# A change to a kernel

A Trainium2 kernel in raw Bass. Each change is traced through the code before it is run; then its result is given, and at the end why.

## The inputs

From the reference program:

~~~python
D_MODEL = 2048
BATCH = 1
SEQ = 256
DEPTH = 1
CHUNK = 64
HEAD_DIM = 64
N_HEADS_SWA = 16
N_KV_SWA = 4
N_HEADS_FOX = 16
WINDOW = 128
WINDOW_CHUNKS = WINDOW // CHUNK
Q_BLOCK = 128
ROPE_THETA = 10000.0
D_FF = 5632
CONV_W = 3
EPS = 1e-5
NEG_INF = -1e30
MIX_WIDTH = (N_HEADS_SWA + N_HEADS_FOX) * HEAD_DIM
SWA_Q = N_HEADS_SWA * HEAD_DIM
SWA_KV = N_KV_SWA * HEAD_DIM
FOX_W = N_HEADS_FOX * HEAD_DIM
IN_SPLITS = (SWA_Q, SWA_KV, SWA_KV, FOX_W, FOX_W, FOX_W, N_HEADS_FOX)
IN_WIDTH = SWA_Q + 2 * SWA_KV + 3 * FOX_W + N_HEADS_FOX
kernel_name = "hymba_swa_sink_fox_convffn"
_drawn_inputs = setup_inputs
def setup_inputs(seed: int = 0) -> dict:
    key = jax.random.key(seed)
    ks = jax.random.split(key, 14)
    f32 = jnp.float32
    x = jax.random.normal(ks[0], (BATCH, SEQ, D_MODEL), f32)
    norm_mix = 1.0 + 0.02 * jax.random.normal(ks[1], (DEPTH, D_MODEL), f32)
    w_in = jax.random.normal(ks[2], (DEPTH, D_MODEL, IN_WIDTH), f32) * D_MODEL ** -0.5
    sinks = 0.5 * jax.random.normal(ks[3], (DEPTH, N_HEADS_SWA), f32)
    b_f = jax.random.uniform(ks[4], (DEPTH, N_HEADS_FOX), f32, 1.0, 5.0)
    w_o = jax.random.normal(ks[5], (DEPTH, MIX_WIDTH, D_MODEL), f32) * MIX_WIDTH ** -0.5
    norm_ffn = 1.0 + 0.02 * jax.random.normal(ks[6], (DEPTH, D_MODEL), f32)
    w_up = jax.random.normal(ks[7], (DEPTH, D_MODEL, 2 * D_FF), f32) * D_MODEL ** -0.5
    conv_w = jax.random.normal(ks[8], (DEPTH, CONV_W, 2 * D_FF), f32) * CONV_W ** -0.5
    conv_b = 0.01 * jax.random.normal(ks[9], (DEPTH, 2 * D_FF), f32)
    w_down = jax.random.normal(ks[10], (DEPTH, D_FF, D_MODEL), f32) * D_FF ** -0.5
    norm_final = 1.0 + 0.02 * jax.random.normal(ks[11], (D_MODEL,), f32)
    return {"x": x, "norm_mix": norm_mix, "w_in": w_in, "sinks": sinks, "b_f": b_f,
            "w_o": w_o, "norm_ffn": norm_ffn, "w_up": w_up, "conv_w": conv_w,
            "conv_b": conv_b, "w_down": w_down, "norm_final": norm_final}
def setup_inputs(seed=0):
    import zlib
    import numpy as np
    out = dict(_drawn_inputs(seed))
    spreads = {}
    factors = {'norm_mix': 5.78, 'sinks': 8.0, 'norm_ffn': 3.85, 'conv_b': 8.0, 'norm_final': 2.909}
    for name, (base, spread) in spreads.items():
        noise = np.random.default_rng([zlib.crc32(name.encode()), seed]).standard_normal(out[name].shape)
        drawn = base * np.exp(spread * noise) if base else spread * noise
        out[name] = __import__('jax').numpy.asarray(drawn.astype(out[name].dtype))
    for name, factor in factors.items():
        out[name] = (out[name] * factor).astype(out[name].dtype)
    return out
~~~

## The kernel

This version passes the check below. Parts that the changes do not touch are left out, as marked.

~~~python
import numpy as np
import concourse.bass as bass
from concourse import mybir
from contextlib import ExitStack
F32 = mybir.dt.float32
R32 = mybir.dt.float32r
ALU = mybir.AluOpType
ACT = mybir.ActivationFunctionType
AX = mybir.AxisListType
P = 128
D = 2048
S = 256
KB = D // P
MT = S // P
HD = 64
NKV = 4
NH = 16
F = 5632
FB = F // P
EPS = 1e-5
QSCALE = HD ** -0.5
COL_QA, COL_KA, COL_VA = 0, 1024, 1280
COL_QF, COL_KF, COL_VF, COL_F = 1536, 2560, 3584, 4608
RING = 4
WARM = 8
WARM_AGAIN = (6, 3)
LEAD = 3
TILE = 1024
VA_COLS = 256 + NH
# ... lines 30 to 36 stand in the diff
T_KA = 4
T_QUAD = 8
QUAD_TILES = 16
T_WO = T_QUAD + QUADS * QUAD_TILES
PAIRS = KB // 2
# ... lines 42 to 63 left out
class Steps:
    def __init__(self, eng, sem):
        self.eng, self.sem, self.base, self.k, self.i, self.per = eng, sem, 0, 0, 0, 0
# ... lines 67 to 72 left out
    def done(self, ins):
        ins.then_inc(self.sem, 1)
        self.k += 1
    def wait(self):
        self.eng.wait_ge(self.sem, self.i * self.per + (self.base + self.k))
# ... lines 78 to 84 left out
def program(nc, x, norm_mix, w_in, sinks, b_f, w_o, norm_ffn, w_up, conv_w, conv_b, w_down, norm_final,
            ident_c, tri_c, mask_b_c, cos_c, sin_c, out):
    ctx = ExitStack()
    with ctx:
        sbuf = Sbuf(nc)
        sb = sbuf.place
        def ps(name, shape):
            return ctx.enter_context(nc.psum_tensor(name, shape, F32))
        def sem(name):
            return ctx.enter_context(nc.semaphore(name))
# ... lines 95 to 99 left out
        act_split = sb("act_split", [P, 2, KB, S], R32)
        act_hi, act_lo = act_split[:, 0], act_split[:, 1]
        ident = sb("ident", [P, P])
        ones = sb("ones", [P, P])
        cst = sb("cst", [P, 384])
        r2b = sb("r2b", [P, S])
# ... lines 106 to 111 left out
        mix_hi = sb("mix_hi", [P, KB, S], R32)
        mix_lo = sb("mix_lo", [P, KB, S], R32)
        va = sb("va", [P, 3, S])
        kta = sb("kta", [P, NKV, S])
        kq = sb("kq", [P, S])
        qa = sb("qa", [P, 2, S])
        kf = sb("kf", [P, 2, S])
        qf = sb("qf", [P, 2, S])
        vf = sb("vf", [P, MT, S])
        prob = sb("prob", [P, 3072])
        prob_t = sb("prob_t", [P, 2560])
        cos_r = sb("cos_r", [P, S])
        sin_r = sb("sin_r", [P, S])
        swap = sb("swap", [P, 2, S])
        rope_a = sb("rope_a", [P, 2, S])
        r1b = sb("r1b", [P, S])
        mask_b = sb("mask_b", [P, P])
        fg = sb("fg", [P, 8, MT, NH])
# ... lines 130 to 132 left out
        fcum = sb("fcum", [P, MT, NH])
# ... lines 134 to 142 left out
        rope_b = sb("rope_b", [P, 2, S])
        diag = sb("diag", [P, MT, P])
        tri_f = sb("tri_f", [P, S])
        tri = sb("tri", [P, S], R32)
# ... lines 147 to 156 left out
        ysq = sb("ysq", [P, MT, 512])
        sbuf.cursor = top
        diag2 = sb("diag2", [P, MT, P])
        assert sbuf.cursor <= nc.sbuf_usable_end
        sbuf.cursor = act_at
# ... lines 162 to 176 stand in the diff
        d_id, d_nrm, d_cnv, d_cst, d_tab, d_gf, d_out = (sem(n) for n in (
            "d_id", "d_nrm", "d_cnv", "d_cst", "d_tab", "d_gf", "d_out"))
        hi_done, lo_done, mm_done = sem("hi_done"), sem("lo_done"), sem("mm_done")
# ... lines 180 to 186 stand in the diff
        f_abs, f_ln, nlf_s, fcum_ps, fcum_s, nft_ps, nft_s, nft_out, bias_s = (sem(n) for n in (
            "f_abs", "f_ln", "nlf_s", "fcum_ps", "fcum_s", "nft_ps", "nft_s", "nft_out",
            "bias_s"))
        tri_s, kta_s, swap_s, krope_s, nsink_s, quad_s, fq_s = (sem(n) for n in (
            "tri_s", "kta_s", "swap_s", "krope_s", "nsink_s", "quad_s", "fq_s"))
        va_s, never_s, sa_s, sf_s, maxa_s, expa_s, read_s, negmax_s, exp_s, proba_s, prob_s = (sem(n) for n in (
            "va_s", "never_s", "sa_s", "sf_s", "maxa_s", "expa_s", "read_s", "negmax_s", "exp_s", "proba_s", "prob_s"))
        pt_ps, pt_s, pv_s, mixhi_s, mixlo_s = (sem(n) for n in ("pt_ps", "pt_s", "pv_s", "mixhi_s", "mixlo_s"))
        y_s, yt_ps, yhi_s, ylo_s, ysq_s, y2_tot, y2_root, r2_s, diag2_s, r2_ps, r2b_s = (sem(n) for n in (
            "y_s", "yt_ps", "yhi_s", "ylo_s", "ysq_s", "y2_tot", "y2_root", "r2_s", "diag2_s", "r2_ps", "r2b_s"))
        pad_s, upr_s, u_s, c0_s, conv_s, silu_s, gated_s, ghi_s, glo_s = (sem(n) for n in (
            "pad_s", "upr_s", "u_s", "c0_s", "conv_s", "silu_s", "gated_s", "ghi_s", "glo_s"))
        z_s, zsq_s, z_tot, z_root, z_rms, fin_a, fin_d, part_s, last_s = (sem(n) for n in (
# ... lines 200 to 212 left out
        rows = flat[:, D:D + 5 * P].rearrange("p (j n) -> p j n", j=5)
# ... lines 214 to 222 left out
        r1c = small[:, 6:8]
# ... lines 224 to 288 left out
        def _(pool):
            pool.memset(ones[:], 1.0).then_inc(ones_s, 1)
            for j in range(3):
                pool.dma_start(rows[0:2 * FB, 1 + j], conv_w[0, j].rearrange("(b p) -> b p", p=P)).then_inc(d_cnv, 16)
            pool.dma_start(rows[0:2 * FB, 4], conv_b.rearrange("a (b p) -> (a b) p", p=P)).then_inc(d_cnv, 16)
            for dst, src in ((nsink[:, 0], sinks[0].partition_broadcast(P)), (nsink[:, 1], sinks[0].partition_broadcast(P)), (bf_b[:], b_f[0].partition_broadcast(P))):
                pool.dma_start(dst, src).then_inc(d_cst, 16)
# ... lines 296 to 298 left out
            pool.wait_ge(evac_a, 1)
# ... lines 300 to 303 left out
            def copy_group_a(j):
                pool.tensor_copy(kq[:], kta[:, bass.ds(j, 1), :].rearrange("p a n -> p (a n)"))
                pool.tensor_copy(vq, va[:, :, bass.ds(j * HD, HD)])
                pool.tensor_copy(nsq[:].rearrange("p h g e -> p g e h"),
                                 nsink[:, :, bass.ds(j * 4, 4)].rearrange("p g (e h) -> p g e h", h=2)).then_inc(quad_s, 1)
            copy_group_a(0)
            pool.tensor_copy(fq[:], fcum[:, :, 0:4]).then_inc(fq_s, 1)
# ... lines 311 to 317 left out
            for n in range(4):
# ... lines 319 to 322 left out
                pool.tensor_tensor(kb[:, :, 2 * P:384], kb[:, :, 2 * P:384], mask, ALU.add).then_inc(bias_s, 1)
            with pool.Fori(1, QUADS) as j:
                pool.wait_ge(mixlo_s, j * 2)
                copy_group_a(j)
                pool.tensor_copy(fq[:], fcum[:, :, bass.ds(j * 4, 4)]).then_inc(fq_s, 1)
            pool.wait_ge(mm_done, T_DOWN)
            pool.dma_start(gfin[:], norm_final.partition_broadcast(P)).then_inc(d_gf, 16)
        @block.scalar
        def _(act):
            act.dma_start(ident[:], ident_c).then_inc(d_id, 16)
            act.dma_start(rows[KB:2 * KB, 0], norm_ffn.rearrange("a (b p) -> (a b) p", p=P)).then_inc(d_nrm, 16)
            st = Steps(act, act_step)
            def split_hi(t, slot):
                act.wait_ge(d_w[slot], (t - slot) * (16 // RING) + 32)
                if not (isinstance(t, int) and t < RING):
                    act.wait_ge(mm_done, t - (RING - 1))
# ... lines 339 to 345 stand in the diff
                act.activation(act_hi[:, c], x_banks[c // 2][:, (c % 2) * S:(c % 2 + 1) * S], ACT.Copy,
# ... lines 347 to 357 stand in the diff
            split_hi(3, 3)
            act.wait_ge(d_x[3], 32)
            for m in range(MT):
                if m > 0:
                    st.wait()
                st.done(act.activation(flat[:, 0:D], nat[:, m, :], ACT.Square, accum_out=ss1[:, m:m + 1]))
                split_hi(4 + m, m)
            act.wait_ge(pad_s, 1)
            st.wait()
            act.activation(root1, ss1, ACT.Sqrt, bias=eps, scale=1.0 / D).then_inc(rms1_root, 1)
            split_hi(6, 2)
            for s in range(4):
                split_hi(T_KA + s + LEAD, (s + LEAD) % RING)
# ... lines 371 to 378 stand in the diff
                    act.activation(va[0:64, 1], va[64:128, 0], ACT.Copy).then_inc(va_s, 1)
                    act.activation(va[64:128, 1], va[0:64, 2], ACT.Copy).then_inc(va_s, 1)
                    act.wait_ge(f_abs, 1)
                    st.done(act.activation(fg[:, 2], fg[:, 1], ACT.Exp, scale=-1.0))
                    st.wait()
                    act.activation(fg[:, 3], fg[:, 2], ACT.Ln, bias=1.0).then_inc(f_ln, 1)
                if s == 2:
                    act.wait_ge(rms1_ps, 1)
# ... lines 387 to 396 stand in the diff
                            act.activation(kta[h * 64:h * 64 + 64, e::2, :], rope_b[e * 64:e * 64 + 64],
                                           ACT.Copy).then_inc(kta_s, 1)
            def attention(s, q):
                if s == SOFTMAX:
                    act.wait_ge(maxa_s, q + 1)
# ... lines 402 to 405 left out
                if s in ACT_EXP:
                    p = ACT_EXP[s]
                    act.wait_ge(negmax_s, q * 2 + (p + 1))
                    for t, (c0, c1) in enumerate(((0, 128), (128, 384))):
                        for h in range(2):
                            pr = prob_f[:, p, h, c0:c1]
# ... lines 412 to 414 left out
                if s == TURN_A:
                    act.wait_ge(pt_ps, q * 3 + 1)
                    act.activation(prob_t[:, 0:1024].rearrange("p (h n) -> p h n", h=2), tr_ps[:], ACT.Copy).then_inc(pt_s, 1)
                if s in TURN:
                    p = TURN[s]
# ... lines 420 to 449 stand in the diff
            def y_squares(n):
                if n > 0:
                    act.wait_ge(ysq_s, MT * n)
                for m in range(MT):
                    act.wait_ge(y_s, 2 * n + m + 1)
                    act.activation(ysq[:, m], nat[:, m, n * 512:(n + 1) * 512], ACT.Square,
                                   accum_out=ss2[:, m, n:n + 1]).then_inc(ysq_s, 1)
            def y_hi(n):
                for b in range(4):
# ... lines 459 to 461 left out
                    act.activation(act_hi[:, k], yt_banks[b // 2][:, (b % 2) * S:(b % 2 + 1) * S], ACT.Copy,
                                   scale=g2[:, k:k + 1]).then_inc(yhi_s, 1)
# ... lines 464 to 470 left out
            def up_step(i, first):
                for s in range(UP_TILES):
                    for t in [LEAD] if first and s == 0 else UP_SPLITS[s]:
                        split_hi(i * UP_TILES + (T_UP + t), t % RING)
                    if first and s == 0:
                        y_hi(GROUPS - 1)
                    if first and s == 1:
                        act.wait_ge(y2_tot, 1)
# ... lines 479 to 485 stand in the diff
                        for b in range(2):
                            act.activation(up_r[:, b], up_banks[v][b][:, S:2 * S], ACT.Copy).then_inc(upr_s, 1)
                        split_hi(i * UP_TILES + (T_UP + s + RING), s % RING)
                        for b in range(2):
                            act.wait_ge(u_s, i * 4 + (2 * v + b + 1))
                            act.activation(conv_o[:, v, b], ub[:, v, b, 2:S + 2], ACT.Identity,
                                           scale=tap(2, i * 2 + (b + v * FB)), bias=tap(3, i * 2 + (b + v * FB))).then_inc(c0_s, 1)
# ... lines 493 to 497 left out
                    if s == 7:
                        for b in range(2):
                            act.wait_ge(gated_s, i * 2 + (b + 1))
                            act.activation(g_hi[:, bass.ds(i * 2 + b, 1), :].rearrange("p a n -> p (a n)"), silu[:, b],
                                           ACT.Copy).then_inc(ghi_s, 1)
# ... lines 503 to 521 left out
            for m in range(MT):
# ... lines 523 to 525 left out
                act.activation(root3[:, m:m + 1], ss3[:, m, 3:4], ACT.Sqrt, bias=part3[:, m:m + 1],
                               scale=1.0 / D).then_inc(z_root, 1)
                act.wait_ge(z_rms, m + 4)
                act.activation(nat[:, m, 0:OUT_CUTS[1]], nat[:, m, 0:OUT_CUTS[1]], ACT.Copy,
                               scale=r3[:, m:m + 1]).then_inc(fin_a, 1)
# ... lines 531 to 533 left out
        def _(dve):
            st = Steps(dve, dve_step)
# ... lines 536 to 542 left out
            dve.wait_ge(cst_c, 1)
            for c in range(KB):
                dve.wait_ge(xhi, c // 2 * 2 + 2)
                dve.scalar_tensor_tensor(act_lo[:, c], x_banks[c // 2][:, (c % 2) * S:(c % 2 + 1) * S], g1[:, c:c + 1],
                                         act_hi[:, c].bitcast(F32), ALU.mult, ALU.subtract).then_inc(xlo, 1)
# ... lines 548 to 551 left out
            dve.tensor_scalar(nsink[:], nsink[:], -1.0, None, ALU.mult).then_inc(nsink_s, 1)
# ... lines 553 to 555 left out
            dve.reciprocal(r1c, root1).then_inc(rms1_done, 1)
            dve.wait_ge(rms1_done, 1)
            dve.wait_ge(d_id, 16)
            for m in range(MT):
                dve.tensor_scalar(diag[:, m], ident[:], r1c[:, m:m + 1], None, ALU.mult).then_inc(diag_done, 1)
# ... lines 561 to 579 stand in the diff
                    st.done(dve.tensor_scalar(fg[:, 4], fg[:, 0], 0.0, None, ALU.min))
                    dve.wait_ge(f_ln, 1)
                    st.wait()
                    st.done(dve.tensor_tensor(fg[:, 5], fg[:, 3], fg[:, 4], ALU.subtract))
                    st.wait()
                    dve.tensor_copy(nlf_hi[:], fg[:, 5]).then_inc(nlf_s, 1)
                    dve.wait_ge(nlf_s, 1)
                    dve.tensor_tensor(nlf_lo[:], fg[:, 5], nlf_hi[:].bitcast(F32), ALU.subtract).then_inc(nlf_s, 1)
                if s == 2:
                    dve.wait_ge(r1b_done, 1)
                    st.done(dve.tensor_tensor(cos_r[:], cos_t[:], r1b[:], ALU.mult))
# ... lines 591 to 601 stand in the diff
                    dve.wait_ge(sa_s, q + 1)
                    nsv = nsq[:].rearrange("p h g e -> p (h g e)")
                    st.done(dve.tensor_reduce(stat_a[:, 0], sc_a, AX.X, ALU.max, negate=True))
                    st.wait()
                    st.done(dve.tensor_tensor(stat_a[:, 0], stat_a[:, 0], nsv, ALU.min))
                    st.wait()
                    dve.tensor_tensor(stat_a[:, 2], stat_a[:, 0], nsv, ALU.subtract).then_inc(maxa_s, 1)
                for p in range(2) if s == SOFTMAX else ():
                    dve.wait_ge(fq_s, q + 1)
                    dve.wait_ge(bias_s, 4)
                    dve.wait_ge(sf_s, q * 2 + (p + 1))
                    bias = key_bias[:, bass.ds(q * 4, 4), :]
                    for t, (c0, c1) in enumerate(((0, 128), (128, 384))):
                        for h in range(2):
                            i = 2 * p + h
                            ins = dve.scalar_tensor_tensor(prob_f[:, p, h, c0:c1], fox_banks[p][h][:, c0:c1],
                                                           fq[:, t, i:i + 1], bias[:, i, c0:c1], ALU.add, ALU.add)
                    ins.then_inc(read_s, 1)
                    dve.wait_ge(read_s, q * 2 + (p + 1))
# ... lines 621 to 624 left out
                if s == DVE_NORM_A:
                    dve.wait_ge(expa_s, q + 1)
                    st.done(dve.tensor_tensor(stat_a[:, 1], stat_a[:, 1], stat_a[:, 3], ALU.add))
                    st.wait()
                    st.done(dve.reciprocal(stat_a[:, 4], stat_a[:, 1]))
                    st.wait()
                    dve.tensor_tensor(prob_a, prob_a, stat_a[:, 4].unsqueeze(2).broadcast_to([P, 8, P]),
                                      ALU.mult).then_inc(proba_s, 1)
                if s in DVE_NORM:
                    p = DVE_NORM[s]
                    dve.wait_ge(exp_s, q * 2 + (p + 1))
                    st.done(dve.reciprocal(stat_f[:, p, 2], stat_f[:, p, 1]))
                    st.wait()
                    for t, (c0, c1) in enumerate(((0, 128), (128, 384))):
                        pr = prob_f[:, p, :, c0:c1]
                        ins = dve.tensor_tensor(pr, pr, stat_f[:, p, 2, 2 * t:2 * t + 2].unsqueeze(2).broadcast_to([P, 2, c1 - c0]),
# ... lines 641 to 667 stand in the diff
                        dve.wait_ge(nft_s, 1)
                        never = sc_ps[0:64, :, 0:256].rearrange("p h (e n) -> p h e n", e=2)[:, :, :, 64:128]
                        dve.memset(never, -1e30).then_inc(never_s, 1)
                    attention(s, j)
            quad(0, False)
            with dve.Fori(1, QUADS) as j:
                st.loop(j, 1, QUAD_STEPS)
                quad(j, True)
                st.end(QUADS)
            def make_y(n):
                for m in range(MT):
                    cols = nat[:, m, n * 512:(n + 1) * 512]
                    dve.tensor_tensor(cols, wo_banks[n % 2][m], cols, ALU.add).then_inc(y_s, 1)
# ... lines 681 to 688 left out
            for s, (n, pair) in enumerate(WO_ORDER):
                split_lo(T_WO + s + LEAD, (s + LEAD) % RING)
                attention(s + NEXT, QUADS - 1)
                if s in WO_LAST:
                    dve.wait_ge(mm_done, T_WO + s + 1)
# ... lines 694 to 696 left out
            def up_step(i, first):
                if not first:
                    st.loop(i, 1, UP_DVE_STEPS)
                for s in range(UP_TILES):
                    for t in [LEAD] if first and s == 0 else UP_SPLITS[s]:
                        split_lo(i * UP_TILES + (T_UP + t), t % RING)
                    if first and s == 0:
                        y_lo(GROUPS - 1)
                        dve.wait_ge(ysq_s, MT * GROUPS)
                        dve.tensor_reduce(tot2, ss2, AX.X, ALU.add).then_inc(y2_tot, 1)
                    if first and s == 1:
                        st.done(dve.memset(ub[:, :, :, 0:2], 0.0))
                        st.wait()
# ... lines 710 to 712 left out
                        for m in range(MT):
                            dve.tensor_scalar(diag2[:, m], ident[:], r2c[:, m:m + 1], None, ALU.mult).then_inc(diag2_s, 1)
                    if s in (3, 7):
# ... lines 716 to 719 left out
                        st.wait()
                        if first and v == 0:
                            dve.wait_ge(r2b_s, 1)
                        for b in range(2):
                            dve.tensor_tensor(ub[:, v, b, 2:S + 2], up_r[:, b], r2b[:], ALU.mult).then_inc(u_s, 1)
# ... lines 725 to 735 left out
                    if s == 7:
# ... lines 737 to 740 left out
                        for b in range(2):
                            dve.wait_ge(ghi_s, i * 2 + (b + 1))
                            ins = dve.tensor_tensor(g_lo[:, bass.ds(i * 2 + b, 1), :].rearrange("p a n -> p (a n)"),
# ... lines 744 to 752 left out
            def make_z(n, tiles):
                bank = sc_ps if n % 2 == 0 else tr_ps
                for m in tiles:
                    dve.tensor_tensor(nat[:, m, n * 512:(n + 1) * 512], bank[:, m],
                                      nat[:, m, n * 512:(n + 1) * 512], ALU.add).then_inc(z_s, 1)
            def gain(n):
                dve.wait_ge(zsq_s, n + 1)
                for m in range(MT):
                    ins = dve.tensor_tensor(nat[:, m, n * 512:(n + 1) * 512], nat[:, m, n * 512:(n + 1) * 512],
                                            gfin[:, n * 512:(n + 1) * 512], ALU.mult)
                ins.then_inc(z_rms, 1)
            for t in range(GROUPS * DOWN_TILES):
# ... lines 765 to 767 left out
                if kt == DOWN_TILES - 1 and n < 3:
                    dve.wait_ge(mm_done, T_DOWN + t + 1)
# ... lines 770 to 774 left out
                if kt == 5 and n == 3:
                    dve.tensor_reduce(small[:, 26:28], ss3[:, :, 0:3], AX.X, ALU.add).then_inc(z_tot, 1)
                    dve.wait_ge(z_tot, 1)
                    dve.tensor_scalar(part3, small[:, 26:28], 1.0 / D, EPS, ALU.mult, ALU.add).then_inc(part_s, 1)
            for m in range(MT):
# ... lines 780 to 786 left out
                st.wait()
                for c0, c1 in zip(OUT_CUTS[1:3], OUT_CUTS[2:4]):
                    dve.tensor_scalar(nat[:, m, c0:c1], nat[:, m, c0:c1], r3[:, m:m + 1], None, ALU.mult).then_inc(fin_d, 1)
                dve.wait_ge(zsq_s, 4 + m)
                dve.tensor_scalar(nat[:, m, 3 * 512:D], z_gain[:, m], r3[:, m:m + 1], None, ALU.mult).then_inc(fin_d, 1)
        @block.tensor
        def _(pe):
# ... lines 794 to 799 left out
            def turn_x_pair(pr):
                pe.wait_ge(d_x[pr // 2], 32)
                if pr == 7:
                    pe.wait_ge(cst_c, 1)
                for b in range(2):
                    for m in range(MT):
                        o = b * S + m * P
                        c = 2 * pr + b
                        ins = pe.transpose(x_banks[pr][:, o:o + P], nat[:, m, c * P:(c + 1) * P], ident[:])
                ins.then_inc(x_t, 1)
            for pr in range(4):
# ... lines 811 to 830 stand in the diff
                wh, wl = narrow(hi, slot), narrow(lo, slot)
                for c in range(4):
                    for m in range(MT):
                        k = 4 * kt + c
                        if c == 3 and m == 1 and kt == PE_SCORES % 4:
                            scores_ready()
                        ins = mm3(bank[:, m * S:(m + 1) * S], act_hi[:, k, m * P:(m + 1) * P],
                                  act_lo[:, k, m * P:(m + 1) * P], wh[:, c], wl[:, c],
                                  start=first and c == 0 and m == 0)
                ins.then_inc(mm_done, 1)
            for kt in range(4):
                pe.wait_ge(lo_done, kt + 1)
                wh, wl = with_gates(hi, kt), with_gates(lo, kt)
# ... lines 844 to 858 stand in the diff
                    for m in range(MT):
                        ins = pe.matmul(sc_ps[:, 0, m * P:(m + 1) * P], ones[:], diag[:, m], start=True, stop=True)
                    ins.then_inc(rms1_ps, 1)
                if kt == 3:
                    pe.wait_ge(nlf_s, 2)
                    pe.wait_ge(tri_s, 1)
                    for m in range(MT):
# ... lines 866 to 878 stand in the diff
                    pe.wait_ge(mixlo_s, j * 2)
                else:
                    pe.wait_ge(never_s, 1)
                    pe.wait_ge(cst_c, 2)
            def scores_a():
                for g, chunks, keys in ((0, (0, 3), (0, 128)), (1, (1, 2), (0, 64))):
                    for p in range(2):
                        for c in range(2):
                            for h in range(2):
                                half, c0 = slice(h * HD, (h + 1) * HD), g * 256 + p * P
                                n = 64 if chunks[c] == 0 else P
                                ins = pe.matmul(sc_ps[c * 64:c * 64 + 64, h, c0:c0 + n],
                                                qa[half, p, chunks[c] * 64:chunks[c] * 64 + 64],
                                                kq[half, keys[c]:keys[c] + n], start=g == 0 and p == 0, stop=True,
                                                skip_group_check=True)
                ins.then_inc(sa_s, 1)
            def scores_fox(p):
                for c0, q0, n in ((0, 0, 128), (128, 128, 256)):
                    for c in range(2):
                        for h in range(2):
                            half = slice(h * HD, (h + 1) * HD)
                            ins = pe.matmul(fox_banks[p][h][c * 64:c * 64 + 64, c0:c0 + n],
                                            qf[half, p, q0 + c * 64:q0 + c * 64 + 64], kf[half, p, 0:n], start=c0 == 0,
                                            stop=True, skip_group_check=True)
                ins.then_inc(sf_s, 1)
            def values_a(q):
                pe.wait_ge(pt_s, q * 3 + 1)
                for v, c0, c1, moving in ((0, 0, 2, lambda h: turned_a[:, h, :, :, 0:64]),
# ... lines 907 to 913 stand in the diff
                pe.wait_ge(pt_s, q * 3 + 3)
                pe.wait_ge(evac_a, q + 2)
                for p in range(2):
# ... lines 917 to 923 stand in the diff
            def attention(s, q):
                if s == TURN_A:
                    pe.wait_ge(proba_s, q + 1)
                    for i in range(8):
                        ins = pe.transpose(tr_ps[:, i // 4, i % 4 * P:(i % 4 + 1) * P], prob_a[:, i], ident[:])
                    ins.then_inc(pt_ps, 1)
                if s in TURN:
                    p = TURN[s]
                    pe.wait_ge(prob_s, q * 2 + (p + 1))
                    pe.wait_ge(pt_s, q * 3 + (p + 1))
# ... lines 934 to 939 left out
                    values_fox(q)
            def quad(j, attend):
                for s in range(QUAD_TILES):
                    n, kt = divmod(s, 4)
                    if kt == 0:
# ... lines 945 to 968 stand in the diff
                        for n, c0, c1 in ((0, 0, S), (1, P, S)):
                            ins = pe.matmul(sc_ps[0:NH, 1, c0:c1], fg[:, 5, n], tri_f[:, 0:c1 - c0], start=n == 0,
                                            stop=n == 1, skip_group_check=True)
                        ins.then_inc(nft_ps, 1)
# ... lines 973 to 979 stand in the diff
                        scores_fox(0)
                        scores_fox(1)
            quad(0, False)
            with pe.Fori(1, QUADS) as j:
# ... lines 984 to 995 left out
            for s, (n, pair) in enumerate(WO_ORDER):
                if s == WO_FIRST[0]:
                    pe.wait_ge(expa_s, QUADS)
                if s == WO_FIRST[1]:
                    pe.wait_ge(evac_d, 3 * QUADS + 1)
                    pe.wait_ge(evac_a, QUADS + 1)
# ... lines 1002 to 1008 left out
                wh, wl = wide(hi, s % RING), wide(lo, s % RING)
# ... lines 1010 to 1014 left out
                ins.then_inc(mm_done, 1)
# ... lines 1016 to 1020 left out
            def up_step(i, first):
                for s in range(UP_TILES):
                    v, kt = divmod(s, 4)
                    if kt == 0:
                        if first:
                            if v == 1:
                                pe.wait_ge(y_s, MT * GROUPS)
# ... lines 1028 to 1032 left out
                    wh, wl = narrow(hi, kt), narrow(lo, kt)
                    for c in range(4):
                        for b in range(2):
                            k = 4 * kt + c
                            pe.matmul(up_banks[v][b].rearrange("p (a n) -> p a n", a=2), wh[:, c, b * P:(b + 1) * P],
                                      act_split[:, :, k, :], start=k == 0, stop=False, skip_group_check=True)
                            ins = pe.matmul(up_banks[v][b][:, 0:S], wl[:, c, b * P:(b + 1) * P], act_hi[:, k],
                                            start=False, stop=True, skip_group_check=True)
                    ins.then_inc(mm_done, 1)
                    if first and s == 0:
                        turn_y(GROUPS - 1)
# ... lines 1044 to 1050 stand in the diff
                up_step(i, False)
            def down(n, kt, tiles):
                bank = sc_ps if n % 2 == 0 else tr_ps
                slot = (n * DOWN_TILES + kt) % RING
                wh, wl = wide(hi, slot), wide(lo, slot)
# ... lines 1056 to 1061 left out
            for n in range(GROUPS):
                for kt in range(DOWN_TILES - (LAST if n == 3 else 0)):
# ... lines 1064 to 1068 left out
                    down(n, kt, range(MT)).then_inc(mm_done, 1)
# ... lines 1070 to 1075 left out
def constants():
# ... lines 1077 to 1080 left out
    tri = np.triu(np.ones((P, P), np.float32))
    q, k = np.arange(P)[:, None], np.arange(S)[None, :]
    def mask(valid):
        both = np.concatenate([valid(q, k[:, :P]), valid(q + P, k)], axis=1)
# ... lines 1085 to 1104 left out
~~~

## The check

Each version is built for the chip and then run in the instruction-level simulator with its race detector on. The run must end, and the outputs must be finite and agree with the reference within bounds. A version can fail by a data race, a semaphore race, a deadlock, NaN or inf, wrong values, a read of memory that it has not written, or a refusal by the build. The simulator fills memory that was never written with NaN and refuses most reads of bytes that still belong to an earlier tile.

## Change 1, to the kernel above

~~~diff
--- before.py
+++ after.py
@@ -30,7 +30,7 @@
 SLOT = 4 * VA_COLS
 QUADS = 4
 UP_STEPS = FB // 2
-QUAD_STEPS = 7
+QUAD_STEPS = 8
 UP_DVE_STEPS = 8
 GROUPS = D // 512
 DOWN_TILES = FB // 2
@@ -162,15 +162,14 @@
         gfin = sb("gfin", [P, D])
         sq_out = sb("sq_out", [P, MT, 512])
         z_gain = sb("z_gain", [P, MT, 512])
-        acc = [ps(f"acc{i}", [P, 512]) for i in range(3)]
+        pj = ps("pj", [P, 4, 512])
         sc_ps = ps("sc_ps", [P, 2, 512])
         tr_ps = ps("tr_ps", [P, 2, 512])
-        pv_ps = ps("pv_ps", [P, 512])
-        x_banks = [acc[0][:], acc[2][:], acc[1][:], sc_ps[:, 0], sc_ps[:, 1], tr_ps[:, 0], tr_ps[:, 1], pv_ps[:]]
-        wo_banks = [(sc_ps[:, 0], sc_ps[:, 1]), (acc[0][:], acc[1][:])]
-        yt_banks = (acc[2][:], pv_ps[:])
-        fox_banks = [(tr_ps[:, 0], tr_ps[:, 1]), (acc[2][:], pv_ps[:])]
-        up_banks = [[tr_ps[:, 0], tr_ps[:, 1]], [acc[1][:], acc[2][:]]]
+        x_banks = [pj[:, 0], pj[:, 1], pj[:, 2], sc_ps[:, 0], sc_ps[:, 1], tr_ps[:, 0], tr_ps[:, 1], pj[:, 3]]
+        wo_banks = [(sc_ps[:, 0], sc_ps[:, 1]), (pj[:, 1], pj[:, 2])]
+        yt_banks = (pj[:, 3], pj[:, 0])
+        fox_banks = [(tr_ps[:, 0], tr_ps[:, 1]), (pj[:, 3], pj[:, 0])]
+        up_banks = [[tr_ps[:, 0], tr_ps[:, 1]], [pj[:, 0], pj[:, 1]]]
         d_w = [sem(f"d_w{i}") for i in range(RING)]
         d_x = [sem(f"d_x{i}") for i in range(4)]
         d_bias = [sem(f"d_bias{i}") for i in range(4)]
@@ -180,7 +179,7 @@
         act_step, dve_step, pool_step = sem("act_step"), sem("dve_step"), sem("pool_step")
         cst_t, cst_c = sem("cst_t"), sem("cst_c")
         x_t, xhi, xlo = sem("x_t"), sem("xhi"), sem("xlo")
-        evac_d, evac_a = sem("evac_d"), sem("evac_a")
+        half_s, kq_s, evac_d, evac_a = sem("half_s"), sem("kq_s"), sem("evac_d"), sem("evac_a")
         ones_s = sem("ones_s")
         rms1_root, rms1_done, diag_done, rms1_ps, r1b_done = (sem(n) for n in (
             "rms1_root", "rms1_done", "diag_done", "rms1_ps", "r1b_done"))
@@ -339,7 +338,7 @@
                 n = SLOT if isinstance(t, int) and t < T_KA else TILE
                 act.activation(hi[:, slot, 0:n], raw[:, slot, 0:n], ACT.Copy).then_inc(hi_done, 1)
             act.wait_ge(cst_t, 1)
-            act.activation(cst[:, 0:2 * KB], pv_ps[:, 0:2 * KB], ACT.Copy).then_inc(cst_c, 1)
+            act.activation(cst[:, 0:2 * KB], pj[:, 3, 0:2 * KB], ACT.Copy).then_inc(cst_c, 1)
             act.wait_ge(cst_c, 1)
             for c in range(KB):
                 act.wait_ge(x_t, c // 2 + 1)
@@ -347,11 +346,14 @@
                                scale=g1[:, c:c + 1]).then_inc(xhi, 1)
                 if c in X_THEN:
                     split_hi(X_THEN.index(c), X_THEN.index(c))
-            def rope_swap(bank, scale):
+            def rope_swap(scale):
+                part = rope_a[:].rearrange("p a n -> p (a n)")
                 for o in range(0, P, 32):
                     i = o ^ 32
-                    ins = act.activation(swap[o:o + 32].rearrange("p a n -> p (a n)"), bank[i:i + 32, :], ACT.Copy, scale=scale)
+                    ins = act.activation(swap[o:o + 32].rearrange("p a n -> p (a n)"), part[i:i + 32], ACT.Copy, scale=scale)
                 ins.then_inc(swap_s, 1)
+            def cross_half(pair, dst):
+                act.activation(dst[:], pj[:, 2 * pair:2 * pair + 2, S:2 * S], ACT.Copy).then_inc(half_s, 1)
             def values(bank, dst):
                 act.activation(dst[:, 0], bank[:, 0:S], ACT.Copy, scale=r1c[:, 0:1])
                 act.activation(dst[:, 1], bank[:, S:2 * S], ACT.Copy, scale=r1c[:, 1:2]).then_inc(evac_a, 1)
@@ -371,8 +373,8 @@
                 if s == 0:
                     act.wait_ge(rms1_done, 1)
                     act.wait_ge(mm_done, 4)
-                    for m, bank in enumerate((acc[0], acc[2])):
-                        ins = act.activation(va[:, 2 * m], bank[:, 0:256], ACT.Copy, scale=r1c[:, m:m + 1])
+                    for m in range(MT):
+                        ins = act.activation(va[:, 2 * m], pj[:, m, 0:256], ACT.Copy, scale=r1c[:, m:m + 1])
                     ins.then_inc(evac_a, 1)
                 if s == 1:
                     act.wait_ge(evac_a, 1)
@@ -387,10 +389,12 @@
                     act.activation(r1b[:], sc_ps[:, 0, 0:S], ACT.Copy).then_inc(r1b_done, 1)
                 if s == 3:
                     act.wait_ge(mm_done, T_KA + 4)
-                    rope_swap(acc[1], 1.0)
+                    cross_half(1, rope_a)
                     act.wait_ge(fcum_ps, 1)
-                    act.activation(fcum[:].rearrange("p a n -> p (a n)"), pv_ps[:, 0:MT * NH], ACT.Copy,
+                    act.activation(fcum[:].rearrange("p a n -> p (a n)"), tr_ps[:, 0, 0:MT * NH], ACT.Copy,
                                    scale=-1.0).then_inc(fcum_s, 1)
+                    act.wait_ge(evac_d, 1)
+                    rope_swap(1.0)
                     act.wait_ge(krope_s, 1)
                     for h in range(2):
                         for e in range(2):
@@ -420,30 +424,41 @@
                     act.wait_ge(pt_ps, q * 3 + (p + 2))
                     act.activation(turned_f[:, p], tr_ps[:, :, 0:384], ACT.Copy).then_inc(pt_s, 1)
                 if s == EVACUATE:
-                    for n, (chunk, bank) in enumerate(((0, pv_ps), (8, acc[2]))):
+                    for n, chunk in enumerate((0, 8)):
                         act.wait_ge(pv_s, q * 2 + (n + 1))
-                        act.activation(mix_hi[:, bass.ds(q * 2 + chunk, 2), :].rearrange("p a n -> p (a n)"), bank[:],
+                        act.activation(mix_hi[:, bass.ds(q * 2 + chunk, 2), :].rearrange("p a n -> p (a n)"), tr_ps[:, n],
                                        ACT.Copy).then_inc(mixhi_s, 1)
             def quad(j, attend):
                 for s in range(QUAD_TILES):
+                    if s in (8, 12):
+                        act.wait_ge(mm_done, j * QUAD_TILES + (T_QUAD + s))
+                        if attend:
+                            act.wait_ge(sf_s, j * 2)
+                        if s == 8:
+                            cross_half(1, kf)
+                        else:
+                            cross_half(0, qf)
                     split_hi(j * QUAD_TILES + (T_QUAD + s + LEAD), (s + LEAD) % RING)
                     if s == 4:
                         act.wait_ge(mm_done, j * QUAD_TILES + (T_QUAD + 4))
                         act.wait_ge(krope_s, j + 1)
-                        rope_swap(acc[0], QSCALE)
+                        cross_half(0, rope_a)
+                    if s == 6:
+                        act.wait_ge(evac_d, j * 3 + 2)
+                        rope_swap(QSCALE)
                     if attend:
                         attention(s + NEXT, j - 1)
                     elif s == 1:
                         act.wait_ge(nft_ps, 1)
                         act.activation(nft[:], sc_ps[0:NH, 1, 0:S], ACT.Copy).then_inc(nft_s, 1)
                         act.wait_ge(cst_t, 2)
-                        act.activation(cst[:, 2 * KB:384], pv_ps[:, 128:480], ACT.Copy).then_inc(cst_c, 1)
+                        act.activation(cst[:, 2 * KB:384], tr_ps[:, 1, 128:480], ACT.Copy).then_inc(cst_c, 1)
                     elif s == 3:
                         act.activation(small[:, 24:25], eps, ACT.Exp)
                     attention(s, j)
                     if s == 15:
                         act.wait_ge(mm_done, j * QUAD_TILES + (T_QUAD + 16))
-                        values(acc[1], vf)
+                        values(pj[:, 2], vf)
             quad(0, False)
             with act.Fori(1, QUADS) as j:
                 quad(j, True)
@@ -479,7 +494,7 @@
                         act.activation(root2, tot2, ACT.Sqrt, bias=eps, scale=1.0 / D).then_inc(y2_root, 1)
                     if first and s == 3:
                         act.wait_ge(r2_ps, 1)
-                        act.activation(r2b[:], acc[0][:, 0:S], ACT.Copy).then_inc(r2b_s, 1)
+                        act.activation(r2b[:], pj[:, 2, 0:S], ACT.Copy).then_inc(r2b_s, 1)
                     if s in (3, 7):
                         v = s // 4
                         act.wait_ge(mm_done, i * UP_TILES + (T_UP + s + 1))
@@ -561,19 +576,22 @@
             split_lo(6, 2)
             dve.wait_ge(d_tab, 64)
             dve.tensor_copy(tri[:], tri_f[:]).then_inc(tri_s, 1)
-            def rope(bank, scale, tmp):
-                dve.scalar_tensor_tensor(tmp[:], bank[:].rearrange("p (a n) -> p a n", a=2), scale,
-                                         cos_r[:].unsqueeze(1).broadcast_to([P, 2, S]), ALU.mult, ALU.mult).then_inc(evac_d, 1)
-            def rope_rest(dst, tmp):
+            def join_halves(pair, dst, n):
+                dve.wait_ge(half_s, n)
+                dve.tensor_tensor(dst[:], dst[:], pj[:, 2 * pair:2 * pair + 2, 0:S], ALU.add).then_inc(evac_d, 1)
+                dve.wait_ge(evac_d, n)
+            def rope(dst, scale):
+                st.done(dve.scalar_tensor_tensor(rope_a[:], rope_a[:], scale,
+                                                 cos_r[:].unsqueeze(1).broadcast_to([P, 2, S]), ALU.mult, ALU.mult))
                 st.done(dve.tensor_tensor(swap[:], swap[:], sin_r[:].unsqueeze(1).broadcast_to([P, 2, S]), ALU.mult))
                 st.wait()
-                return dve.tensor_tensor(dst[:], tmp[:], swap[:], ALU.add)
+                return dve.tensor_tensor(dst[:], rope_a[:], swap[:], ALU.add)
             for s in range(4):
                 split_lo(T_KA + s + LEAD, (s + LEAD) % RING)
                 if s == 1:
                     dve.wait_ge(evac_a, 1)
-                    for m, bank in enumerate((acc[0], acc[2])):
-                        st.done(dve.scalar_tensor_tensor(fg[:, 0, m], bank[:, 256:VA_COLS], r1c[:, m:m + 1],
+                    for m in range(MT):
+                        st.done(dve.scalar_tensor_tensor(fg[:, 0, m], pj[:, m, 256:VA_COLS], r1c[:, m:m + 1],
                                                          bf_b[:], ALU.mult, ALU.add))
                     st.wait()
                     dve.scalar_tensor_tensor(fg[:, 1], fg[:, 0], -1.0, fg[:, 0], ALU.mult, ALU.max).then_inc(f_abs, 1)
@@ -591,11 +609,9 @@
                     st.done(dve.tensor_tensor(sin_r[:], sin_t[:], r1b[:], ALU.mult))
                     st.wait()
                 if s == 3:
-                    dve.wait_ge(mm_done, T_KA + 4)
+                    join_halves(1, rope_a, 1)
                     dve.wait_ge(swap_s, 1)
-                    rope(acc[1], 1.0, rope_a)
-                    dve.wait_ge(evac_d, 1)
-                    rope_rest(rope_b, rope_a).then_inc(krope_s, 1)
+                    rope(rope_b, 1.0).then_inc(krope_s, 1)
             def attention(s, q):
                 if s == SOFTMAX:
                     dve.wait_ge(quad_s, q + 1)
@@ -641,27 +657,24 @@
                                                 ALU.mult)
                     ins.then_inc(prob_s, 1)
                 if s == EVACUATE:
-                    for n, (chunk, bank) in enumerate(((0, pv_ps), (8, acc[2]))):
+                    for n, chunk in enumerate((0, 8)):
                         dve.wait_ge(mixhi_s, q * 2 + (n + 1))
                         mh = mix_hi[:, bass.ds(q * 2 + chunk, 2), :].rearrange("p a n -> p (a n)").bitcast(F32)
-                        dve.tensor_tensor(mix_lo[:, bass.ds(q * 2 + chunk, 2), :].rearrange("p a n -> p (a n)"), bank[:], mh,
+                        dve.tensor_tensor(mix_lo[:, bass.ds(q * 2 + chunk, 2), :].rearrange("p a n -> p (a n)"), tr_ps[:, n], mh,
                                           ALU.subtract).then_inc(mixlo_s, 1)
             def quad(j, attend):
                 for s in range(QUAD_TILES):
                     if s in (8, 12):
-                        dve.wait_ge(mm_done, j * QUAD_TILES + (T_QUAD + s))
-                        bank, dst, scale = (acc[1], kf, 1.0) if s == 8 else (acc[0], qf, QSCALE)
-                        dve.scalar_tensor_tensor(dst[:], bank[:].rearrange("p (a n) -> p a n", a=2), scale,
-                                                 r1b[:].unsqueeze(1).broadcast_to([P, 2, S]), ALU.mult,
-                                                 ALU.mult).then_inc(evac_d, 1)
+                        pair, dst, scale = (1, kf, 1.0) if s == 8 else (0, qf, QSCALE)
+                        join_halves(pair, dst, j * 3 + (3 if s == 8 else 4))
+                        dve.scalar_tensor_tensor(dst[:], dst[:], scale, r1b[:].unsqueeze(1).broadcast_to([P, 2, S]), ALU.mult,
+                                                 ALU.mult).then_inc(kq_s, 1)
                     split_lo(j * QUAD_TILES + (T_QUAD + s + LEAD), (s + LEAD) % RING)
-                    if s == 5:
-                        dve.wait_ge(mm_done, j * QUAD_TILES + (T_QUAD + 4))
+                    if s == 4:
+                        join_halves(0, rope_a, j * 3 + 2)
+                    if s == 7:
                         dve.wait_ge(swap_s, j + 2)
-                        rope(acc[0], QSCALE, rope_a)
-                    if s == 9:
-                        dve.wait_ge(evac_d, j * 3 + 2)
-                        rope_rest(qa, rope_a).then_inc(krope_s, 1)
+                        rope(qa, QSCALE).then_inc(krope_s, 1)
                     if attend:
                         attention(s + NEXT, j - 1)
                     elif s == 3:
@@ -811,20 +824,24 @@
                 turn_x_pair(pr)
                 if pr == 0:
                     pe.wait_ge(d_nrm, 32)
-                    pe.transpose(pv_ps[:, 0:2 * KB], rows[0:2 * KB, 0, :], ident[0:2 * KB, 0:2 * KB]).then_inc(cst_t, 1)
+                    pe.transpose(pj[:, 3, 0:2 * KB], rows[0:2 * KB, 0, :], ident[0:2 * KB, 0:2 * KB]).then_inc(cst_t, 1)
                 if pr in (1, 3):
                     warm(WARM_AGAIN[pr // 2])
             def mm3(dst, a_hi, a_lo, b_hi, b_lo, start=False):
                 pe.matmul(dst, a_hi, b_hi, start=start, stop=False, skip_group_check=True)
                 pe.matmul(dst, a_hi, b_lo, start=False, stop=False, skip_group_check=True)
                 return pe.matmul(dst, a_lo, b_hi, start=False, stop=True, skip_group_check=True)
-            def features(t, slot, bank, kt, a_hi, a_lo, first):
+            def features(t, slot, pair, kt, first):
                 pe.wait_ge(lo_done, t + 1)
                 wh, wl = narrow(hi, slot), narrow(lo, slot)
                 for c in range(4):
+                    k = 4 * kt + c
                     for b in range(2):
-                        ins = mm3(bank[:, b * S:(b + 1) * S], wh[:, c, b * P:(b + 1) * P], wl[:, c, b * P:(b + 1) * P],
-                                  a_hi[:, 4 * kt + c], a_lo[:, 4 * kt + c], start=first and c == 0 and b == 0)
+                        bank = pj[:, 2 * pair + b]
+                        pe.matmul(bank.rearrange("p (a n) -> p a n", a=2), wh[:, c, b * P:(b + 1) * P], act_split[:, :, k, :],
+                                  start=first and c == 0, stop=False, skip_group_check=True)
+                        ins = pe.matmul(bank[:, 0:S], wl[:, c, b * P:(b + 1) * P], act_hi[:, k], start=False, stop=True,
+                                        skip_group_check=True)
                 ins.then_inc(mm_done, 1)
             def tokens(t, slot, bank, kt, first, scores_ready):
                 pe.wait_ge(lo_done, t + 1)
@@ -844,15 +861,15 @@
                 for c in range(4):
                     k = 4 * kt + c
                     pe.wait_ge(xlo, k + 1 if k else 4)
-                    for m, bank in enumerate((acc[0], acc[2])):
-                        ins = mm3(bank[:, 0:VA_COLS], act_hi[:, k, m * P:(m + 1) * P],
+                    for m in range(MT):
+                        ins = mm3(pj[:, m, 0:VA_COLS], act_hi[:, k, m * P:(m + 1) * P],
                                   act_lo[:, k, m * P:(m + 1) * P], wh[:, c], wl[:, c], start=k == 0)
                 ins.then_inc(mm_done, 1)
                 if kt == 0:
                     for pr in range(4, 8):
                         turn_x_pair(pr)
             for kt in range(4):
-                features(T_KA + kt, kt, acc[1], kt, act_hi, act_lo, kt == 0)
+                features(T_KA + kt, kt, 1, kt, kt == 0)
                 if kt == 2:
                     pe.wait_ge(ones_s, 1)
                     pe.wait_ge(diag_done, 2)
@@ -866,13 +883,14 @@
                         for k in range(m + 1):
                             t0 = 0 if k == m else P
                             for n, part in enumerate((nlf_hi, nlf_lo)):
-                                ins = pe.matmul(pv_ps[:, m * NH:(m + 1) * NH], tri[:, t0:t0 + P], part[:, k],
+                                ins = pe.matmul(tr_ps[:, 0, m * NH:(m + 1) * NH], tri[:, t0:t0 + P], part[:, k],
                                                 start=m == 0 and k == 0 and n == 0, stop=True, skip_group_check=True)
                     ins.then_inc(fcum_ps, 1)
             def scores_ready(j, attend):
                 pe.wait_ge(quad_s, j + 1)
                 pe.wait_ge(krope_s, j + 2)
                 pe.wait_ge(evac_d, j * 3 + 4)
+                pe.wait_ge(kq_s, j * 2 + 2)
                 if attend:
                     pe.wait_ge(expa_s, j)
                     pe.wait_ge(pt_s, j * 3)
@@ -907,7 +925,7 @@
                                           (1, 2, 3, lambda h: turned_a[:, h, 1:2, :, 64:128]),
                                           (2, 3, 4, lambda h: turned_a[:, h, 0:1, :, 64:128])):
                     for h in range(2):
-                        dst = pv_ps[h * HD:(h + 1) * HD].rearrange("k (e c n) -> k c e n", e=2, c=4)[:, c0:c1]
+                        dst = tr_ps[h * HD:(h + 1) * HD, 0].rearrange("k (e c n) -> k c e n", e=2, c=4)[:, c0:c1]
                         ins = pe.matmul(dst, vq[:, v], moving(h), start=v == 0, stop=True, skip_group_check=True)
                 ins.then_inc(pv_s, 1)
             def values_fox(q):
@@ -917,7 +935,7 @@
                     for k in range(2):
                         for h in range(2):
                             i = p * 2 + h
-                            ins = pe.matmul(acc[2][h * HD:(h + 1) * HD, p * S + k * P:(p + 1) * S], vf[:, k, i * HD:(i + 1) * HD],
+                            ins = pe.matmul(tr_ps[h * HD:(h + 1) * HD, 1, p * S + k * P:(p + 1) * S], vf[:, k, i * HD:(i + 1) * HD],
                                             turned_f[:, p, h, k * S:S + k * P], start=p == 0 and k == 0, stop=k == 1,
                                             skip_group_check=True)
                 ins.then_inc(pv_s, 1)
@@ -945,24 +963,23 @@
                         if n == 0:
                             if attend:
                                 pe.wait_ge(evac_d, j * 3 + 1)
+                                pe.wait_ge(read_s, j * 2)
                             else:
                                 pe.wait_ge(evac_a, 1)
                         if n == 1:
                             if attend:
                                 pe.wait_ge(evac_a, j + 1)
                             else:
-                                pe.wait_ge(swap_s, 1)
                                 pe.wait_ge(evac_d, 1)
                         if n == 2:
-                            pe.wait_ge(swap_s, j + 2)
                             pe.wait_ge(evac_d, j * 3 + 2)
                         if n == 3:
                             pe.wait_ge(evac_d, j * 3 + 3)
                     t = j * QUAD_TILES + (T_QUAD + s)
                     if n < 3:
-                        features(t, kt, acc[n % 2], kt, act_hi, act_lo, kt == 0)
+                        features(t, kt, n % 2, kt, kt == 0)
                     else:
-                        tokens(t, kt, acc[1], kt, kt == 0, lambda: scores_ready(j, attend))
+                        tokens(t, kt, pj[:, 2], kt, kt == 0, lambda: scores_ready(j, attend))
                     if attend:
                         attention(s + NEXT, j - 1)
                     elif s == 1:
@@ -973,7 +990,7 @@
                         pe.wait_ge(d_cnv, 64)
                         pe.wait_ge(fcum_s, 1)
                         for k in range(4):
-                            ins = pe.transpose(pv_ps[:, 128 + 88 * k:216 + 88 * k], rows[0:88, 1 + k, :], ident[0:88, 0:88])
+                            ins = pe.transpose(tr_ps[:, 1, 128 + 88 * k:216 + 88 * k], rows[0:88, 1 + k, :], ident[0:88, 0:88])
                         ins.then_inc(cst_t, 1)
                     if s == PE_SCORES:
                         scores_a()
@@ -1044,7 +1061,7 @@
                     if first and s == 2:
                         for m in range(MT):
                             pe.wait_ge(diag2_s, m + 1)
-                            ins = pe.matmul(acc[0][:, m * P:(m + 1) * P], ones[:], diag2[:, m], start=True, stop=True)
+                            ins = pe.matmul(pj[:, 2, m * P:(m + 1) * P], ones[:], diag2[:, m], start=True, stop=True)
                         ins.then_inc(r2_ps, 1)
             up_step(0, True)
             with pe.Fori(1, UP_STEPS) as i:
~~~

### Trace

1. The hunks in order.
   - `QUAD_STEPS` goes from 7 to 8.
   - PSUM names: `pj` takes four banks, replacing `acc` and `pv_ps`, and all bank aliases are remapped.
   - New semaphores `half_s` and `kq_s`.
   - ACT: `cst` is read from `pj[:, 3]`. `rope_swap` reads `rope_a`, `cross_half` is new, and `va` is read from `pj[:, m]`. `fcum` is read from `tr_ps` bank 0 and the constants from `tr_ps` bank 1. Attention evacuates `tr_ps[:, n]`, and `values` and `r2b` read `pj[:, 2]`.
   - DVE: `join_halves`, a new `rope`, the gate reads, the mix_lo evacuation, and the steps moved inside `quad`.
   - PE: `features` writes two banks, the fcum and constant transposes move, and the waits at n = 0, 1, 2 and in `scores_ready` change. `values_a` writes `tr_ps` bank 0, `values_fox` writes `tr_ps` bank 1, and the r2 matmul writes `pj[:, 2]`.

2. Space and step count. `pj` 4 + `sc_ps` 2 + `tr_ps` 2 = 8 banks, the full PSUM. The old quad had one counted step in `rope_rest`. The new `rope` has two `st.done`, so 7 + 1 = 8, matching the constant.

3. Arithmetic of `features`. The first matmul writes 512 columns of one bank: wh·hi in 0:256 and wh·lo in 256:512, with `start` at c = 0 for each bank. The second adds wl·hi to 0:256. The sum of the halves is the old three-term product. The output is exactly one 2 KiB bank, and each bank's start covers all of it, so no group clears another.

4. Do the halves meet in order? `cross_half` increments `half_s`: 1 in the KA phase, then 3j+2, 3j+3, 3j+4 at s = 4, 8, 12. `join_halves` waits for the same values and raises `evac_d` to the same values. For j = 0: 2, 3, 4; j = 1: 5, 6, 7; j = 3: 11, 12, 13. ACT and DVE touch the same banks only across `half_s`, so no collision arises there.

5. Does `rope_a` survive its reader? ACT waits `evac_d` 3j+2 before `rope_swap` at s = 6; DVE waits `swap_s` j+2 at s = 7 before rewriting `rope_a`. At s = 4 of the next trip, ACT waits `krope_s` for the preceding rope, so neither `rope_a` nor `swap` is overwritten early. Inside `rope`, one `st.wait()` covers both preceding writes.

6. `kf` and `qf`. ACT now writes them, with `sf_s >= 2j` guarding the previous fox matmuls. DVE scales after its own `evac_d` wait, giving `kq_s` 2j+1 and 2j+2. `scores_ready` waits `kq_s` 2j+2. The raw sum is therefore not read by PE.

7. Projection banks. For n = 0, banks 0 and 1 need the last qf join (`evac_d` 3j+1) and the fox readers (`read_s` 2j). For n = 1, banks 2 and 3 need `values` (`evac_a` j+1) and the already waited `read_s`. The first trip uses `evac_d` 1, which follows both KA readers. For n = 2, 3j+2 follows both halves of qa; for n = 3, 3j+3 follows kf. The removed `swap_s` waits guarded PSUM reads that no longer exist.

8. Can the new `read_s` wait hang? At j = 1 it needs 2, given by DVE's `SOFTMAX` step. DVE can pass step 0 of the quad without PE's new tile, because `split_hi` at s = 0 needs only the earlier tiles. The value of `SOFTMAX` is left out, so no cycle is shown.

9. Setup banks. VA starts at k = 0 after `xlo >= 4`, when x pairs 0 and 1 (banks 0 and 1) have been read. KA uses banks 2 and 3 after all `xlo`. Pair 7 waits `cst_c` before rewriting bank 3. PE's `nlf_s` wait also places DVE's gate reads before quad 0. The constants at `tr_ps` bank 1 are read before `cst_c` 2, which PE awaits before scores.

10. Tail banks. wo uses 1 and 2 after `evac_d` 3·QUADS+1 and `evac_a` QUADS+1. The r2 matmul into bank 2 follows diag2, hence all y squares and all y writes. Up v = 1 uses banks 0 and 1; the last y transpose in bank 0 must be split before kt = 3 of v = 0 can use k = 15 (the exact wait is left out).

11. Attention outputs in `tr_ps`. This pair also holds the transposes: TURN_A fills both banks, and each TURN fills 0:384 of both. ACT evacuates them with `act.activation(turned_f[:, p], tr_ps[:, :, 0:384], ACT.Copy).then_inc(pt_s, 1)`, the p = 1 copy bringing `pt_s` to 3q+3. Is `values_a` behind that read? It opens with `pe.wait_ge(pt_s, q * 3 + 1)`, unchanged, which proves only that the TURN_A copy is finished. Its first matmul writes `tr_ps[h * HD:(h + 1) * HD, 0]`.

12. For q = 0: `values_a` passes at `pt_s` = 1. TURN p = 0 needs 1 and p = 1 needs 2; the copy of p = 1 gives 3. `values_fox` waits 3, but it comes after `values_a`. If `values_a` stands after TURN p = 1, its write to bank 0 may meet ACT's read of the same bank. The Trainium skill's PSUM page calls two engines on one bank and quadrant at once a collision, with wrong reads. Formerly the target was `pv_ps`, which TURN never used, so 3q+1 was enough.

13. Does the other placement help? If `values_a` stands before a TURN, that TURN's transposes overwrite bank 0 before the `EVACUATE` read of `tr_ps[:, 0]`, because TURN waits only `pt_s`, never `mixhi_s` or `mixlo_s`. The call site is left out; both placements lack a printed direct guard.

14. Could the weight ring order it indirectly? PE tile s+4 needs a split that ACT issues at step s+1, after its copy at step s. Only a gap of about four steps between TURN p = 1 and the values step would close this. The step constants are left out, and the attention stages share some fifteen steps, so such a gap is doubtful.

15. Reuse afterwards is closed: the next fox scores in `tr_ps` wait `mixlo_s` 2j. The weak place is the entry to `values_a`. The forecast is an unordered PE write against ACT's read in `tr_ps` bank 0, ahead of any value difference. A pass would rest on the unseen step spacing.

Verdict before the run: it fails with a data race (chance of passing: 36 in 100).

### Result

The version failed with a data race.

~~~text
PsumBankConflict: PSUM bank conflict (core 0): Activation READ(tr_ps) and the earlier PE WRITE(tr_ps) both use PSUM bank 6, partitions 0-31, and nothing orders them: the earlier instruction is PE instruction #645 and engine Activation is only synchronized with PE instructions through #628.
Prior Instruction I-3638 :  PE Matmult wait:S[pt_s]>=R[PE_tmp_3575] out=[dt.float32@tr_ps_set:[[1024, 64], [64, 2], [256, 2], [1, 64]]] in=[dt.float32@prob_t_71_set:[[2560, 128], [128, 4], [1, 64]], dt.float32@prob_70_set+2688:[[3072, 128], [1, 64]]] start_tensor_calc=True stop_tensor_calc=True tile_size=(128, 64) tile_position=(0, 0) 
Current Instruction I-1113 : ACT Activation wait:S[pt_ps]>=R[Activation_tmp_1110] out=[dt.float32@prob_t_71_set+1792:[[2560, 128], [1, 768]]] in=[dt.float32@tr_ps_set:[[1024, 128], [512, 2], [1, 384]], 0, 1, 0] func=ActivationFunctionType.Copy  update:S[pt_s]++1
~~~

## Trying a fix

Step 12 found it: PE #645 is the first `values_a` matmul into bank 6, and Activation's read is the p = 1 TURN copy (`prob_t` +1792), synchronized only through #628. The entry wait must count all three copies, 3q+3; #645 already stands after those transposes.

~~~diff
--- before.py
+++ after.py
@@ -921,5 +921,5 @@
                 ins.then_inc(sf_s, 1)
             def values_a(q):
-                pe.wait_ge(pt_s, q * 3 + 1)
+                pe.wait_ge(pt_s, q * 3 + 3)
                 for v, c0, c1, moving in ((0, 0, 2, lambda h: turned_a[:, h, :, :, 0:64]),
                                           (1, 2, 3, lambda h: turned_a[:, h, 1:2, :, 64:128]),
~~~

At `pt_s` = 3q+3 both TURN copies have left `tr_ps`, so `values_a` may overwrite bank 0 and `values_fox` bank 1. The p = 1 transposes precede `values_a` in PE order, so the copy can finish without it and no circular wait appears; no counter changes. The next fox scores wait for `mixlo_s`. The remaining risk is a second fault in the unprinted output, y or up waits, which the stopped run never reached. Chance of passing: 83 in 100.

The patched version passed the check.

The pass confirms that entry at 3q+3 orders `values_a` behind both TURN copies, with no circular wait; the patched version was not run on a chip. It cures the fault. The equal wait in `values_fox` is now redundant and could go. The other hunks are not proven one by one.

## Why change 1 failed

The rule is that of the Trainium skill's PSUM page: a TensorE write and a ScalarE read of one bank and quadrant must be ordered, whichever operand the write is waiting for. Before the change `pv_ps` kept the output apart, since no TURN copy read it, so 3q+1 was enough for `turned_a`. By that page a chip could be harmed too: colliding reads mostly return wrong data, and an early write also replaces the transposed values.

The trace in hindsight. Steps 11 and 12 decided it, and the message confirms the first placement in step 12. That leaves step 13's other placement aside: `values_a` stands after the transposes of both TURN steps. Step 14's doubt is settled too: the weight ring did not order the pair. Steps 12 to 14 rested on the left-out call site and step constants, step 8 on `SOFTMAX` and step 10 on an unseen wait; the patched version's pass shows no hang and no race there.

Step 13 is false in "TURN waits only `pt_s`": the printed code also waits `prob_s`, q * 2 + (p + 1). That wait does not follow the `EVACUATE` reads of the same quad either, so the step's conclusion is unchanged. Step 15 holds for the fox scores it names; for the use of `tr_ps` after the last quad no direct wait is printed.

To carry over. When a matmul output moves into a PSUM bank that other stages also use, recount its entry wait against the last read or write of that bank by another engine in the quadrants it writes, not only against the readiness of its own operands.
